# A change to a kernel

A Trainium2 kernel in Tile. Each change is traced through the code before it is run; then its result is given, and at the end why.

## The inputs

From the reference program:

~~~python
D_MODEL = 2048
BATCH = 1
SEQ = 512
DEPTH = 1
POOL_WINDOWS = (2, 4, 8, 16)
POOL_GROUPS = 4
POOL_GROUP_DIM = D_MODEL // 16
POOL_WIDTH = POOL_GROUPS * POOL_GROUP_DIM
GDN_HEAD_DIM = 128
GDN_HEADS = (3 * D_MODEL // 8) // GDN_HEAD_DIM
GDN_WIDTH = GDN_HEADS * GDN_HEAD_DIM
GDN_CONV = 4
GDN_CHUNK = 64
LRU_BLOCK_DIM = 128
LRU_WIDTH = D_MODEL - POOL_WIDTH - GDN_WIDTH
LRU_BLOCKS = LRU_WIDTH // LRU_BLOCK_DIM
LRU_CONV = 4
LRU_C = 8.0
IN_SIZES = (POOL_WIDTH, GDN_WIDTH, GDN_WIDTH, GDN_WIDTH, GDN_WIDTH, GDN_HEADS, GDN_HEADS, LRU_WIDTH, LRU_WIDTH)
IN_COLS = POOL_WIDTH + 4 * GDN_WIDTH + 2 * GDN_HEADS + 2 * LRU_WIDTH
D_FF = 3 * D_MODEL
FFN_CONV = 3
EPS = 1e-6
kernel_name = 'hymba_pool_gdn_rglru_convffn'
_drawn_inputs = setup_inputs
def setup_inputs(seed: int = 0) -> dict:
    key = jax.random.key(seed)
    ks = jax.random.split(key, 24)
    f32 = jnp.float32
    L = DEPTH
    nrm = lambda k, shape, sc: jax.random.normal(k, shape, f32) * sc
    gain = lambda k, shape: 1.0 + 0.02 * jax.random.normal(k, shape, f32)
    dt = jnp.exp(jax.random.uniform(ks[8], (L, GDN_HEADS), f32, np.log(1e-3), np.log(1e-1)))
    a0 = jax.random.uniform(ks[17], (L, LRU_WIDTH), f32, 0.9, 0.999) ** (1.0 / LRU_C)
    return {
        'x': nrm(ks[0], (BATCH, SEQ, D_MODEL), 1.0),
        'norm1_w': gain(ks[1], (L, D_MODEL)),
        'w_in': nrm(ks[2], (L, D_MODEL, IN_COLS), D_MODEL ** -0.5),
        'pool_w': nrm(ks[3], (L, POOL_GROUPS, POOL_GROUP_DIM, POOL_GROUP_DIM), POOL_GROUP_DIM ** -0.5),
        'pool_b': nrm(ks[4], (L, POOL_GROUPS, POOL_GROUP_DIM), 0.01),
        'pool_scale': 0.5 + 0.05 * jax.random.normal(ks[5], (L, POOL_WIDTH), f32),
        'gdn_conv_w': nrm(ks[6], (L, GDN_CONV, 3 * GDN_WIDTH), GDN_CONV ** -0.5),
        'gdn_a_log': jnp.log(jax.random.uniform(ks[7], (L, GDN_HEADS), f32, 1.0, 16.0)),
        'gdn_dt_bias': dt + jnp.log(-jnp.expm1(-dt)),
        'gdn_norm_w': gain(ks[9], (L, GDN_HEAD_DIM)),
        'lru_conv_w': nrm(ks[10], (L, LRU_CONV, LRU_WIDTH), LRU_CONV ** -0.5),
        'lru_conv_b': nrm(ks[11], (L, LRU_WIDTH), 0.01),
        'lru_wa': nrm(ks[12], (L, LRU_BLOCKS, LRU_BLOCK_DIM, LRU_BLOCK_DIM), LRU_BLOCK_DIM ** -0.5),
        'lru_ba': nrm(ks[13], (L, LRU_WIDTH), 0.01),
        'lru_wx': nrm(ks[14], (L, LRU_BLOCKS, LRU_BLOCK_DIM, LRU_BLOCK_DIM), LRU_BLOCK_DIM ** -0.5),
        'lru_bx': nrm(ks[15], (L, LRU_WIDTH), 0.01),
        'lru_lambda': jnp.log(a0 / (1.0 - a0)),
        'w_out': nrm(ks[16], (L, D_MODEL, D_MODEL), D_MODEL ** -0.5),
        'norm2_w': gain(ks[18], (L, D_MODEL)),
        'ffn_up': nrm(ks[19], (L, D_MODEL, 2 * D_FF), D_MODEL ** -0.5),
        'ffn_conv_w': nrm(ks[20], (L, FFN_CONV, D_FF), FFN_CONV ** -0.5),
        'ffn_down': nrm(ks[21], (L, D_FF, D_MODEL), D_FF ** -0.5),
        'final_norm_w': gain(ks[22], (D_MODEL,)),
    }
def setup_inputs(seed=0):
    import zlib
    import numpy as np
    out = dict(_drawn_inputs(seed))
    spreads = {}
    factors = {'norm1_w': 3.662,
     'pool_b': 64.0,
     'gdn_norm_w': 6.837,
     'lru_conv_b': 2.936,
     'lru_ba': 64.0,
     'lru_bx': 64.0,
     'norm2_w': 11.508,
     'final_norm_w': 7.944,
     'pool_scale': 6.437}
    for name, (base, spread) in spreads.items():
        noise = np.random.default_rng([zlib.crc32(name.encode()), seed]).standard_normal(out[name].shape)
        drawn = base * np.exp(spread * noise) if base else spread * noise
        out[name] = __import__('jax').numpy.asarray(drawn.astype(out[name].dtype))
    for name, factor in factors.items():
        out[name] = (out[name] * factor).astype(out[name].dtype)
    return out
~~~

## The kernel

This version passes the check below. Parts that the changes do not touch are left out, as marked.

~~~python
from contextlib import ExitStack
import numpy as np
import concourse.bass as bass
import concourse.tile as tile
from concourse import mybir
F32 = mybir.dt.float32
F32R = mybir.dt.float32r
BF16 = mybir.dt.bfloat16
I32 = mybir.dt.int32
AF = mybir.ActivationFunctionType
ALU = mybir.AluOpType
AX = mybir.AxisListType
PSUM = bass.MemoryType.PSUM
DRAM = bass.MemoryType.DRAM
P = 128
S = 512
D = 2048
KT = D // P
NC = S // P
H = 6
# ... lines 21 to 23 left out
NFF = 48
EPS = 1e-6
NT = 11
NW = 4
# ... lines 28 to 42 left out
UNITS = [(_k, _i, COL0[_k] + P * _i) for _k, _i in ORDER]
NU = len(UNITS)
KORDER = [0, 1, 2, 3] + [10 + i for i in range(6)] + [4 + i for i in range(6)]
HT, HK = S // 2, KT // 2
BLOCKS, SUMS = ["a11", "a12", "a22"], ["s3", "s1", "s2", "s4"]
DORD = [d + 8 * i for d in range(8) for i in range(2)]
G = 2
# ... lines 50 to 58 left out
class Body:
    def __init__(self, tc, io):
        self.tc, self.nc, self.io = tc, tc.nc, io
        self.now, self.cos, self.polling = 0.0, [], False
# ... lines 63 to 124 left out
        pt = self.aux.tile([P, S], F32, tag="aux", name=f"ps_{tag}")
# ... lines 126 to 133 left out
        ps = self.aux.tile([P, S], F32, tag="aux", name=f"{tag}_ps")
        for c in range(n):
            self.mm_s(ps[:, c * P:(c + 1) * P], rt[:, c:c + 1].broadcast_to([P, P]), self.ident)
        nc.scalar.copy(out=out, in_=ps[:, 0:n * P])
        self.rtok = rt
    def prep(self, src, name, pre="w"):
        nc = self.nc
        raw = self.wp.tile([P, 1024], F32, tag="raw", name=f"raw_{name}", bufs=3)
        nc.sync.dma_start(out=raw, in_=src)
        pool, n = (self.wp, NW) if pre == "w" else (self.wd, ND)
        hi = pool.tile([P, 1024], F32R, tag=pre + "hi", name=f"hi_{name}", bufs=n)
        lo = pool.tile([P, 1024], F32R, tag=pre + "lo", name=f"lo_{name}", bufs=n)
        nc.scalar.copy(out=hi, in_=raw)
        nc.vector.tensor_tensor(out=lo, in0=raw, in1=hi.bitcast(F32), op=ALU.subtract)
        return hi, lo
# ... lines 149 to 152 left out
    def mm3(self, ps, hi, lo, sl, a, b, start, stop):
        nc = self.nc
        nc.tensor.matmul(ps, hi[:, sl], a, start=start, stop=False)
        nc.tensor.matmul(ps, hi[:, sl], b, start=False, stop=False)
        nc.tensor.matmul(ps, lo[:, sl], a, start=False, stop=stop)
    def gemm(self, units, ah, al, before=None):
        for kt in range(KT):
# ... lines 160 to 162 left out
            for ps, wts in units:
                hi, lo = wts[kt // 8]
                self.mm3(ps, hi, lo, sl, ah[kt], al[kt], kt == 0, kt == KT - 1)
                self.step(3 * T_R)
    def prm(self, name, i=0):
        return self.prmt[:, COL[name] + i:COL[name] + i + 1]
    def square_into(self, ssum, x, pool, d, tag, bufs, eng):
# ... lines 170 to 173 left out
        sq = pool.tile([P, ssum.shape[1]], F32, tag=tag, name=f"sq{d}", bufs=bufs)
        nc.scalar.activation(sq, x, AF.Square)
        eng.tensor_tensor(out=ssum, in0=ssum, in1=sq, op=ALU.add)
    def split(self, x, n, name, scale=None):
        nc = self.nc
        h = self.ap_.tile([P, S], F32R, tag=f"ah{n}", name=f"{name}h{n}")
        l = self.ap_.tile([P, S], F32R, tag=f"al{n}", name=f"{name}l{n}")
        if scale is None:
            nc.scalar.copy(out=h, in_=x)
            nc.vector.tensor_tensor(out=l, in0=x, in1=h.bitcast(F32), op=ALU.subtract)
        else:
            nc.scalar.activation(h, x, AF.Copy, scale=scale)
            nc.vector.scalar_tensor_tensor(out=l, in0=x, scalar=scale, in1=h.bitcast(F32),
                                           op0=ALU.mult, op1=ALU.subtract)
        return h, l
    def run(self):
        tc, nc, io = self.tc, self.nc, self.io
        with ExitStack() as ctx:
            pool = lambda name, **k: ctx.enter_context(tc.tile_pool(name=name, **k))
            self.cp = cp = pool("const", bufs=1)
            self.sm = pool("small", bufs=1)
            self.wp = pool("wts", bufs=1)
            self.ap_ = pool("acts", bufs=1)
            self.mm = pool("mm", bufs=4, space=PSUM)
            self.aux = pool("aux", bufs=4, space=PSUM)
            self.dr = pool("scratch", bufs=1, space=DRAM)
            ctx.enter_context(tc.manual_schedule(engines=MANUAL))
            self.prmt = cp.tile([P, NPRM], F32, name="prmt")
            cst = cp.tile([P, 4, P], F32, name="cst")
            self.ident, self.upper, self.mask, self.ones = (cst[:, i, :] for i in range(4))
            self.cst = cst
            self.in_phase()
            self.out_phase()
    def psum(self, name):
        return self.mm.tile([P, S], F32, tag="mm", name=name)
    def auxt(self, name):
        return self.aux.tile([P, NC, P], F32, tag="aux", name=name)
    def tmp(self, name, shape=None, dt=F32):
        return self.tp.tile(shape or [P, S], dt, tag="t", name=name, bufs=NT)
    def parts(self, x, hi, lo):
        self.nc.scalar.copy(out=hi, in_=x)
        self.nc.vector.tensor_tensor(out=lo, in0=x, in1=hi.bitcast(F32), op=ALU.subtract)
    def in_phase(self):
        tc, nc, io = self.tc, self.nc, self.io
        with ExitStack() as ctx:
# ... lines 219 to 231 left out
            ssum = self.tmp("ssum1")
            psab = self.psum("psab")
            first = [self.psum("ps_f0"), self.psum("ps_f1")]
# ... lines 235 to 261 left out
            for kt in range(KT):
# ... lines 263 to 274 left out
                for u in range(2):
                    hi, lo = wts[u][kt // 8]
# ... lines 277 to 289 left out
            for n in range(2, NU):
                ps = self.psum(f"ps_u{n}")
                self.gemm([(ps, wts.pop(n))], ah, al)
                if n + 2 < NU:
                    wts[n + 2] = self.prep_unit(io["w_in"][n + 2], f"in{n + 2}")
                else:
                    out_w[n + 2 - NU] = [self.prep_half(io["w_out"][DORD[n + 2 - NU]], 0, f"o{n + 2 - NU}")]
# ... lines 297 to 303 left out
            for d in range(2):
                out_w[d].append(self.prep_half(io["w_out"][DORD[d]], 1, f"o{d}"))
            self.ah, self.al = [], []
            def take(kt):
                for n in range(len(self.ah), min(KT, kt + 3)):
# ... lines 309 to 312 left out
                    h, l = self.split(self.y[k], n, "y")
                    self.ah.append(h)
                    self.al.append(l)
# ... lines 316 to 318 left out
            self.out_w = [None, None] + [self.prep_unit(io["w_out"][DORD[d]], f"o{d}") for d in (2, 3)]
    def start(self, n, ps):
        kind, i, _ = UNITS[n]
# ... lines 322 to 339 left out
    def conv(self, x1, out, wname, i, K, bias=None):
        nc = self.nc
        w = lambda k: self.prm(wname, i * K + k)
        if bias is None:
            nc.scalar.activation(out, x1, AF.Copy, scale=w(K - 1))
        else:
            nc.scalar.activation(out, x1, AF.Identity, bias=bias, scale=w(K - 1))
        for d in range(1, K):
            nc.vector.scalar_tensor_tensor(out=out[:, d:], in0=x1[:, :S - d], scalar=w(K - 1 - d), in1=out[:, d:],
                                           op0=ALU.mult, op1=ALU.add)
    def gdn_gates(self, ssum, psab):
        nc, g1, io = self.nc, self.g1, self.io
        n = NC * H
        sel = g1.tile([P, 12], F32, name="sel")
        nc.sync.dma_start(out=sel, in_=io["sel"])
        hb = g1.tile([P, 2, H], F32, name="hb")
        nc.sync.dma_start(out=hb, in_=io["hb"].broadcast_to([P, 2, H]))
        abT = self.tmp("abT")
        nc.scalar.copy(out=abT, in_=psab)
        yield 1.5
        yield from self.token_rstd(ssum, g1, "n1", self.rstd)
        self.norm_ready = True
        pst = self.aux.tile([P, S], F32, tag="aux", name="ps_ab")
        for c in range(NC):
            nc.tensor.matmul(pst[:, c * 12:(c + 1) * 12], abT[:, c * P:(c + 1) * P], sel, start=True, stop=True)
            self.now += 0.43
# ... lines 366 to 368 left out
        t3 = lambda nm: g1.tile([P, NC, H], F32, name=nm)
        f2 = lambda t: t.rearrange("p c h -> p (c h)")
        beta, g, x, ea = t3("beta"), t3("g"), t3("gx"), g1.tile([P, 1, H], F32, name="ea")
        nc.vector.tensor_tensor(out=x, in0=ab[:, :, 0:H], in1=hb[:, 1:2, :].broadcast_to([P, NC, H]), op=ALU.add)
        nc.scalar.activation(beta, ab[:, :, H:2 * H], AF.Sigmoid)
        nc.scalar.activation(ea, hb[:, 0:1, :], AF.Exp)
        self.softplus(g1, f2(g), f2(x), n, "spg")
        nc.vector.scalar_tensor_tensor(out=g, in0=g, scalar=-1.0, in1=ea.broadcast_to([P, NC, H]),
                                       op0=ALU.mult, op1=ALU.mult)
        yield 17.0
        psg = self.aux.tile([P, S], F32, tag="aux", name="ps_g")
        nc.tensor.matmul(psg[:, 0:n], self.upper, f2(g), start=True, stop=True)
        nc.tensor.matmul(psg[:, n:2 * n], self.ones, f2(g), start=True, stop=True)
        self.now += 0.9
        G = g1.tile([P, 2, NC, H], F32, name="G")
        nc.vector.tensor_copy(G.rearrange("p a c h -> p (a c h)"), psg[:, 0:2 * n])
        eG = g1.tile([P, 2, NC, H], F32, name="eG")
        nc.scalar.activation(eG.rearrange("p a c h -> p (a c h)"), G.rearrange("p a c h -> p (a c h)"), AF.Exp)
        eD = t3("eD")
        nc.vector.tensor_tensor(out=eD, in0=G[:, 1], in1=G[:, 0], op=ALU.subtract)
# ... lines 389 to 391 left out
        self.gg, self.G, self.eGl, self.eG, self.neG, self.eD, self.beta = g, G[:, 0], eG[:, 1], eG[:, 0], neG, eD, beta
# ... lines 393 to 396 left out
    def gdn_front(self, kind, h, ps):
# ... lines 398 to 422 left out
        sq = self.tmp(f"sq_{kind}{h}", [P, NC, P])
        ss = gp.tile([P, NC], F32, tag=f"ss_{kind}", name=f"ss_{kind}{h}", bufs=2)
        for c in range(NC):
            nc.scalar.activation(sq[:, c, :], tok[:, c, :], AF.Square, accum_out=ss[:, c:c + 1])
        nc.vector.tensor_scalar(ss, ss, EPS, None, op0=ALU.add)
# ... lines 428 to 436 left out
            at = gp.tile([P, NC, P], F32, tag="at", name=f"at{h}", bufs=2)
# ... lines 438 to 453 left out
        for c in range(NC):
            nc.vector.scalar_tensor_tensor(out=ft[:, c, :], in0=pg[:, c, :], scalar=self.G[:, c, h:h + 1],
                                           in1=self.mask, op0=ALU.subtract, op1=ALU.min)
# ... lines 457 to 463 left out
        nc.scalar.copy(out=kbT, in_=pk)
# ... lines 465 to 474 left out
    def gdn_pair(self, p):
# ... lines 476 to 489 left out
        for j in range(31):
# ... lines 491 to 494 left out
            nc.gpsimd.tensor_tensor(out=tl[:, j + 1:32, 0:j + 1], in0=tl[:, j + 1:32, 0:j + 1], in1=t,
                                    op=ALU.subtract)
# ... lines 497 to 513 left out
    def tri_inverse(self, h, LT, T, TT):
        nc = self.nc
        for lev in (32, 64):
            px = self.auxt(f"ps_x{h}_{lev}")
            for c in range(NC):
                self.mm_s(px[:, c, :], LT[:, c, :], T[:, c, :])
            X = self.tmp(f"X{h}_{lev}", [P, NC, P])
            nc.scalar.copy(out=X, in_=px)
            yield 5.0
            py = self.auxt(f"ps_yt{h}_{lev}")
# ... lines 524 to 535 left out
    def gdn_scan(self, h):
# ... lines 537 to 539 left out
        TT, at, kbT, bv, kd, qT = hd["TT"], hd["at"], hd["kbT"], hd["bv"], hd["kd"], hd["q"]
        o = self.tmp(f"o{h}", [P, NC, P])
        mo = gp.tile([P, NC], F32, tag="mo", name=f"mo{h}", bufs=2)
        sq = self.tmp(f"sqo{h}", [P, NC, P])
        st = None
        small = lambda tag, nm: self.tp.tile([P, P], F32, tag=tag, name=nm, bufs=3 if tag == "st" else 2)
        for c in range(NC):
            if c == 0:
                r = bv[:, 0, :]
            else:
                a = self.auxt(f"ps_s{h}_{c}")
                self.mm_s(a[:, 0, :], kbT[:, c, :], st)
                self.mm_s(a[:, 1, :], qT[:, c * P:(c + 1) * P], st)
                r = small("r", f"r{h}_{c}")
                nc.vector.scalar_tensor_tensor(out=r, in0=a[:, 0, :], scalar=self.neG[:, c, h:h + 1], in1=bv[:, c, :],
                                               op0=ALU.mult, op1=ALU.add)
                o1 = small("o1", f"o1{h}_{c}")
                nc.scalar.activation(o1, a[:, 1, :], AF.Copy, scale=self.eG[:, c, h:h + 1])
                yield Y1
            b = self.auxt(f"ps_v{h}_{c}")
            self.mm_s(b[:, 0, :], TT[:, c, :], r)
            vn = small("vn", f"vn{h}_{c}")
            nc.scalar.copy(out=vn, in_=b[:, 0, :])
            yield Y2
            if c < NC - 1:
                d = self.auxt(f"ps_d{h}_{c}")
                self.mm_s(d[:, 0, :], kd[:, c, :], vn)
                st2 = small("st", f"st{h}_{c}")
                if c == 0:
                    nc.vector.tensor_copy(st2, d[:, 0, :])
                else:
                    nc.vector.scalar_tensor_tensor(out=st2, in0=st, scalar=self.eGl[:, c, h:h + 1], in1=d[:, 0, :],
                                                   op0=ALU.mult, op1=ALU.add)
                st = st2
            po = self.auxt(f"ps_o{h}_{c}")
# ... lines 575 to 577 left out
            else:
                nc.vector.tensor_tensor(out=o[:, c, :], in0=po[:, 0, :], in1=o1, op=ALU.add)
            nc.scalar.activation(sq[:, c, :], o[:, c, :], AF.Square, accum_out=mo[:, c:c + 1])
# ... lines 581 to 585 left out
        nc.vector.tensor_scalar(mo, mo, EPS, None, op0=ALU.add)
# ... lines 587 to 595 left out
        nc.scalar.activation(yt, pt.rearrange("p c d -> p (c d)"), AF.Copy, scale=self.prm("gnw"))
# ... lines 597 to 613 left out
    def lru_front(self, b, ps):
        nc, io = self.nc, self.io
        wl = self.tmp(f"wl{b}", [P, 2, P])
        nc.sync.dma_start(out=wl, in_=io["w_lru"][:, :, b, :])
        x1 = self.evac(ps, f"xr{b}")
        xc = self.tmp(f"xc{b}")
        self.conv(x1, xc, "lcw", b, 4, bias=self.prm("lcb", b))
        w2 = self.tmp(f"w2_{b}", [P, 2, 2 * P], F32R)
        self.parts(wl.rearrange("p a c -> p (a c)"), w2[:, 0, :], w2[:, 1, :])
        xh, xl = self.tmp(f"xch{b}", dt=F32R), self.tmp(f"xcl{b}", dt=F32R)
        self.parts(xc, xh, xl)
        yield 12.0
        gates = []
        for gi, bn in enumerate(("lba", "lbx")):
            pg = self.aux.tile([P, S], F32, tag="aux", name=f"ps_l{b}_{gi}")
            self.mm3(pg, w2[:, 0, :], w2[:, 1, :], slice(gi * P, gi * P + P), xh, xl, True, True)
            self.now += 3 * T_R
            t = self.tmp(f"lg{b}_{gi}")
            nc.scalar.activation(t, pg, AF.Sigmoid, bias=self.prm(bn, b))
            gates.append(t)
# ... lines 634 to 636 left out
        nc.scalar.activation(a, r, AF.Exp, scale=self.sc[:, b:b + 1])
        nc.scalar.activation(r, r, AF.Tanh, scale=self.nsc[:, b:b + 1])
        a2 = self.tmp(f"la2{b}")
        nc.gpsimd.tensor_tensor(out=a2, in0=a, in1=a, op=ALU.mult)
        nc.vector.scalar_tensor_tensor(out=a2, in0=a2, scalar=1.0, in1=r, op0=ALU.add, op1=ALU.mult)
# ... lines 642 to 645 left out
        nc.vector.tensor_tensor_scan(out=hh, data0=a, data1=i, initial=0.0, op0=ALU.mult, op1=ALU.add)
# ... lines 647 to 657 left out
    def pool_mixer(self, g, ps):
        nc = self.nc
        win = WINS[g]
        wp = self.tmp(f"wp{g}", [P, P])
        nc.sync.dma_start(out=wp, in_=self.io["w_pool"][:, g, :])
        u = self.evac(ps, f"u{g}")
        s, k = u, 1
        while k < win:
            s2 = self.tmp(f"pl{g}_{k}")
            nc.scalar.copy(out=s2[:, :k], in_=s[:, :k])
            nc.vector.tensor_tensor(out=s2[:, k:], in0=s[:, k:], in1=s[:, :S - k], op=ALU.add)
            s, k = s2, 2 * k
        d = self.tmp(f"pd{g}")
        nc.vector.scalar_tensor_tensor(out=d, in0=s, scalar=1.0 / win, in1=u, op0=ALU.mult, op1=ALU.subtract)
        nc.vector.tensor_tensor(out=d[:, :win], in0=s[:, :win], in1=self.rcnt[:, g, :win], op=ALU.mult)
        nc.vector.tensor_tensor(out=d[:, :win], in0=d[:, :win], in1=u[:, :win], op=ALU.subtract)
        w2 = self.tmp(f"wp2_{g}", [P, 2, P], F32R)
        self.parts(wp, w2[:, 0, :], w2[:, 1, :])
        dh, dl = self.tmp(f"pdh{g}", dt=F32R), self.tmp(f"pdl{g}", dt=F32R)
        self.parts(d, dh, dl)
        yield 9.0
        pp = self.aux.tile([P, S], F32, tag="aux", name=f"ps_p{g}")
        self.mm3(pp, w2[:, 0, :], w2[:, 1, :], slice(0, P), dh, dl, True, True)
        self.now += 3 * T_R
        y = self.gp.tile([P, S], F32, tag=("kT", "ft")[g % 2], name=f"y_pool{g}", bufs=2)
        nc.vector.tensor_scalar(y, pp, self.prm("pb", g), self.prm("psc", g), op0=ALU.add, op1=ALU.mult)
        self.y[g] = y
    def out_phase(self):
        tc, nc, io = self.tc, self.nc, self.io
        with ExitStack() as ctx:
# ... lines 688 to 707 stand in the diff
            self.forms = {f: [None] * HK for f in BLOCKS + SUMS}
            free = [f"{t}{n}" for n in range(KT) for t in ("ah", "al")]
            tt = nc.vector.tensor_tensor
            st = {}
            def act_tile(name, shape):
                return self.ap_.tile(shape, F32R, tag=free.pop(0), name=name)
            def sums(p):
# ... lines 715 to 721 stand in the diff
                tt(out=t[:, 2, :], in0=t[:, 1, :], in1=a11, op=ALU.subtract)
                tt(out=t[:, 3, :], in0=t[:, 2, :], in1=a12, op=ALU.add)
                tt(out=t[:, 0, :], in0=a11, in1=a21, op=ALU.subtract)
            def split_sums(p):
                t = st.pop(p)
                if p < HK - 2:
                    fh, fl = (ep.tile([P, 4, HT], F32R, tag=f"ea{2 * p + i}", name=f"fs{i}_{p}") for i in range(2))
                    nc.scalar.copy(out=fh, in_=t)
                    tt(out=fl, in0=t, in1=fh.bitcast(F32), op=ALU.subtract)
                    for i, f in enumerate(SUMS):
                        self.forms[f][p] = fh[:, i, :], fl[:, i, :]
                    return
                for n in range(2):
                    fh, fl = (act_tile(f"fs{i}_{p}_{n}", [P, 2, HT]) for i in range(2))
                    nc.scalar.copy(out=fh, in_=t[:, 2 * n:2 * n + 2, :])
                    tt(out=fl, in0=t[:, 2 * n:2 * n + 2, :], in1=fh.bitcast(F32), op=ALU.subtract)
                    for i in range(2):
                        self.forms[SUMS[2 * n + i]][p] = fh[:, i, :], fl[:, i, :]
            def split_block(x, h, l, d):
                nc.scalar.activation(h, x, AF.Copy, scale=self.prm("n2", d))
                nc.vector.scalar_tensor_tensor(out=l, in0=x, scalar=self.prm("n2", d), in1=h.bitcast(F32),
# ... lines 743 to 764 stand in the diff
                out_done(d, ps)
                squares(d, nc.gpsimd)
                if d >= HK:
                    sums(d - HK)
                    if d - HK < HK - 2:
                        split_sums(d - HK)
            def norm2():
                yield 5.0
                yield from self.token_rstd(ssum, g2, "n2", rstd)
            for n in range(2):
                finished(n, self.first_out[n])
            wts = self.out_w
            wts += [[] for _ in range(KT - len(wts))]
            half = lambda n, i: wts[n].append(self.prep_half(io["w_out"][DORD[n]], i, f"o{n}"))
            for n in range(2, KT - 2):
                ps = self.psum(f"ps_o{n}")
                self.gemm([(ps, wts[n])], self.ah, self.al)
                if n + 2 < KT - 2:
                    half(n + 2, 0)
                    half(n + 2, 1)
                elif n + 2 == KT - 2:
                    half(KT - 2, 0)
                    half(KT - 1, 0)
                else:
                    half(KT - 2, 1)
                    half(KT - 1, 1)
                if n < KT - 3:
                    finished(n, ps)
            up = UpProjection(self, ep, rstd)
            ctx.enter_context(tc.manual_schedule(engines={mybir.EngineType.DVE, mybir.EngineType.Activation,
                                                          mybir.EngineType.Pool}))
            def during(kt):
                if kt == 0:
                    finished(KT - 3, ps)
                elif kt == 2:
                    split_sums(HK - 2)
                elif kt == 3:
                    up.load(up.LEAD)
                p = {4: 0, 5: 1, 7: 2, 8: 3, 10: 4, 11: 5, 13: 6}.get(kt)
                if p is not None:
                    first_block(p)
                    second_blocks(p)
                if kt in (9, 12):
                    up.split(1 if kt == 9 else 2)
            last = [self.psum(f"ps_o{n}") for n in (KT - 2, KT - 1)]
            self.gemm([(last[i], wts[KT - 2 + i]) for i in range(2)], self.ah, self.al, before=during)
            for i in range(2):
                out_done(DORD[KT - 2 + i], last[i])
            first_block(HK - 1)
            up.split(3)
            sums(HK - 1)
            split_sums(HK - 1)
# ... lines 817 to 862 stand in the diff
            r3 = g2.tile([P, 2, HS], F32, tag="rstd", name="rstd3")
            pts, norm_row = {}, {}
            AFTER = 9
            def sums(t, parts, last=False):
                first = t not in pts
                if first:
                    pts[t] = self.mm.tile([P, S], F32, tag="mm", name=f"ps_n3_{t}")
                for i, q in enumerate(parts):
                    for c in range(HS // P):
                        nc.tensor.matmul(pts[t][:, c:c + 1], q[:, c * P:(c + 1) * P], self.ones[:, 0:1],
                                         start=first and i == 0 and c == 0, stop=last and i == len(parts) - 1,
                                         skip_group_check=True)
                        self.now += 0.21
            def finish(t, late):
                sl = slice(t * HS, (t + 1) * HS)
                for d in range(ND_, KT):
                    nc.scalar.activation(acc[d][:, sl], acc[d][:, sl], AF.Copy, scale=self.prm("nf", d))
                yield 4.0 if t == 0 else 0.5
                n = HS // P
                sums(t, late[-2:] + [s3[:, t, :]], last=True)
                pt = pts[t]
                ms = g2.tile([P, n], F32, tag=f"ms{n}", name=f"ms3_{t}", bufs=2)
                nc.vector.tensor_scalar(ms, pt[:, 0:n], 1.0 / D, EPS, op0=ALU.mult, op1=ALU.add)
# ... lines 886 to 888 left out
                ps = self.aux.tile([P, S], F32, tag="aux", name=f"n3_ps{t}")
                for c in range(n):
                    self.mm_s(ps[:, c * P:(c + 1) * P], rt[:, c:c + 1].broadcast_to([P, P]), self.ident)
                nc.scalar.copy(out=r3[:, t, :], in_=ps[:, 0:HS])
                norm_row[t] = ps
            def scale(t, e):
                sl = slice(t * HS, (t + 1) * HS)
                a = acc[e][:, sl]
                if e < ND_:
                    nc.vector.scalar_tensor_tensor(out=a, in0=a, scalar=self.prm("nf", e), in1=norm_row[t][:, 0:HS],
                                                   op0=ALU.mult, op1=ALU.mult)
                else:
                    nc.gpsimd.tensor_tensor(out=a, in0=a, in1=r3[:, t, :], op=ALU.mult)
                if e % 2:
                    nc.sync.dma_start(out=io["outT"][:, e - 1:e + 1, sl], in_=acc2[e // 2][:, :, sl])
            for t in range(2):
                sl = slice(t * HS, (t + 1) * HS)
                late, ps8, n8 = [], {}, 8 if t == 0 else 0
                def part(d, i):
                    hi, lo = wl[d // 8][i]
                    wsl = slice((d % 8) * P, (d % 8) * P + P)
                    self.mm3(ps8[d][:, :HS], hi, lo, wsl, gh[j0 + i][:, sl], gl[j0 + i][:, sl], i == 0, i == G - 1)
                    self.step(3 * T_R * HS / S)
                def parts(ds):
                    for d in ds:
                        pl, tag = (self.mm, "mm") if d % 2 else (self.aux, "aux")
                        ps8[d] = pl.tile([P, S], F32, tag=tag, name=f"ps_e{t}_{d}")
                        part(d, 0)
                    for d in ds:
                        for i in range(1, G):
                            part(d, i)
                        a = acc[d][:, sl]
                        nc.vector.tensor_tensor(out=a, in0=a, in1=ps8[d][:, :HS], op=ALU.add)
                        q = self.ap_.tile([P, HS], F32, tag=("ah", "al")[t] + str(d), name=f"sq3_{t}_{d}")
                        if d == 0:
                            nc.scalar.activation(s3[:, t, :], a, AF.Square)
                            continue
                        nc.scalar.activation(q, a, AF.Square)
                        if d < KT - NP[t]:
                            nc.gpsimd.tensor_tensor(out=s3[:, t, :], in0=s3[:, t, :], in1=q, op=ALU.add)
                        else:
                            late.append(q)
                            if len(late) > 2:
                                sums(t, late[-3:-2])
                        if t == 1 and d > AFTER:
                            self.ensure(lambda: 0 in norm_row)
                            scale(0, d - AFTER - 1)
                            if d - AFTER - 1 + ND_ < KT:
                                scale(0, d - AFTER - 1 + ND_)
                if n8:
                    parts(range(n8))
                for d in range(n8, KT):
                    parts([d])
                if t == 1:
                    for e in range(KT - AFTER - 1, ND_):
                        scale(0, e)
                self.spawn(finish(t, late))
            self.ensure(lambda: not self.cos)
            for e in (0, 1, 10, 2, 3, 11, 4, 5, 12, 6, 7, 13, 8, 9, 14, 15):
                scale(1, e)
class UpProjection:
    SLOT = {"b11": 0, "t1": 3, "b22": 4, "b21": 5, "t2": 6, "t3": 8, "t4": 9}
    ACT_FORM = {"b22": "s4", "b11": "a11", "t3": "s3", "t1": "s1", "t2": "s2", "b21": "a12", "t4": "a22"}
    CHAIN = {"b11": ("ra", (0, 0)), "t1": ("ra", (1, 0)), "t2": ("ra", (1, 1)), "t4": ("ra", (0, 1)),
             "b22": ("rb", (1, 1)), "t3": ("rb", (1, 0)), "b21": ("rc", (0, 1))}
    NEXT = {"b11": "t1", "t1": "t2", "t2": "t4", "b22": "t3"}
    TAG = {"ra": ("raw", 3), "rb": ("r1", 2), "rc": ("r3", 1)}
    BANK = {"b22": "z", "t1": "z", "b11": "x", "b21": "x", "t2": "y", "t3": "y", "t4": "y"}
    LAG, LEAD = 3, 7
    def __init__(self, body, ep, rstd):
        self.b, self.nc, self.ep, self.rstd = body, body.nc, ep, rstd
        self.slots = sorted(((1 if (j, f) == (1, "b11") else 7 * j + o, j, f)
                             for j in range(NFF) for f, o in self.SLOT.items()))
        self.raw, self.parts, self.bank, self.st = {}, {}, {}, {}
        self.todo, self.gd = {}, {}
        self.n_load = self.n_split = 0
    def block(self, j, f):
        g, i = self.CHAIN[f][1]
        return self.b.io["w_up"][j, g][:, 8 * i:8 * i + 8, :].rearrange("p k c -> p (k c)")
    def load(self, n):
        while self.n_load < min(n, len(self.slots)):
            _, j, f = self.slots[self.n_load]
            self.n_load += 1
            if f in ("b22", "b11", "b21"):
                r = self.CHAIN[f][0]
                tag, bufs = self.TAG[r]
                pool = self.b.wp if tag == "raw" else self.ep
                t = pool.tile([P, 1024], F32, tag=tag, name=f"{r}{j}", bufs=bufs)
                self.nc.sync.dma_start(out=t, in_=self.block(j, f))
                self.raw[j, r] = t
    def split(self, n):
        nc, wp = self.nc, self.b.wp
        while self.n_split < min(n, len(self.slots)):
            _, j, f = self.slots[self.n_split]
            self.n_split += 1
            raw = self.raw[j, self.CHAIN[f][0]]
            hi = wp.tile([P, 1024], F32R, tag="whi", name=f"hi_{f}_{j}", bufs=NW)
            lo = wp.tile([P, 1024], F32R, tag="wlo", name=f"lo_{f}_{j}", bufs=NW)
            nc.scalar.copy(out=hi, in_=raw)
            nc.vector.tensor_tensor(out=lo, in0=raw, in1=hi.bitcast(F32), op=ALU.subtract)
            self.parts[j, f] = hi, lo
            if f in self.NEXT:
                nc.gpsimd.dma_start(out=raw, in_=self.block(j, self.NEXT[f]), accum_op=ALU.add)
    def product(self, j, f):
        nc, b = self.nc, self.b
        k = self.BANK[f]
        first = (j, k) not in self.bank
        if first:
            pool, tag = (b.aux, "aux") if k == "z" else (b.mm, "mm")
            self.bank[j, k] = pool.tile([P, S], F32, tag=tag, name=f"ps_{k}{j}")
        ps = self.bank[j, k][:, 0:HT]
        hi, lo = self.parts.pop((j, f))
        for kt in range(HK):
            sl = slice(kt * P, kt * P + P)
            ta, tb = b.forms[self.ACT_FORM[f]][kt]
            st, en = first and kt == 0, kt == HK - 1
            mm = lambda w, x, s, e: nc.tensor.matmul(ps, w[:, sl], x, start=s, stop=e, skip_group_check=True)
            mm(hi, ta, st, False)
            mm(hi, tb, False, False)
            mm(lo, ta, False, en)
        b.step(8 * 0.36)
    def stage(self, j, f):
        nc, ep, b = self.nc, self.ep, self.b
        x, y, z = (self.bank.get((j, k)) for k in "xyz")
        ps = lambda t: t[:, 0:HT]
# ... lines 1014 to 1020 stand in the diff
        s = self.st[j]
# ... lines 1022 to 1028 stand in the diff
            tt(out=s["gv"][:, 1, 0:HT], in0=ps(z), in1=s["v"], op=ALU.subtract)
        elif f == "t3":
            gv = s["gv"]
            tt(out=s["u3"], in0=s["p1"], in1=ps(y), op=ALU.add)
            tt(out=gv[:, 1, HT:S], in0=s["z1"], in1=s["u3"], op=ALU.subtract)
            at(1, lambda: tt(out=gv[:, 1, :], in0=gv[:, 1, :], in1=self.rstd, op=ALU.mult))
# ... lines 1035 to 1041 stand in the diff
            def gelu():
                nc.scalar.activation(h[:, 1, :], h[:, 1, :], AF.Gelu_apprx_tanh)
            def mul():
                tt(out=gv[:, 1, :], in0=gv[:, 1, :], in1=h[:, 1, :], op=ALU.mult)
                self.gd[j] = b.dr.tile([P, S], F32, name=f"g{j}")
            at(1, conv)
            at(2, gelu)
# ... lines 1049 to 1066 stand in the diff
    ch = lambda v: v.reshape(-1, P).T
    r = {}
    x = a["x"][0]
    r["x"] = c(x)
    r["xT"] = c(x.reshape(S, KT, P).transpose(2, 1, 0))
    w = a["w_in"][0].reshape(KT, P, -1)
    r["w_in"] = c(np.stack([w[:, :, c0:c0 + P].transpose(1, 0, 2) for _, _, c0 in UNITS]))
    r["w_ab"] = c(w[:, :, A0:A0 + 12].transpose(1, 0, 2))
    wo = a["w_out"][0].reshape(KT, P, KT, P)[np.array(KORDER)]
    r["w_out"] = c(wo.transpose(2, 1, 0, 3))
    r["w_up"] = c(a["ffn_up"][0].reshape(KT, P, 2, NFF, P).transpose(3, 2, 1, 0, 4))
    r["w_down"] = c(a["ffn_down"][0].reshape(NFF, P, D))
    r["w_lru"] = c(np.stack([a["lru_wa"][0], a["lru_wx"][0]]).transpose(2, 0, 1, 3))
    r["w_pool"] = c(a["pool_w"][0].transpose(1, 0, 2))
    taps = lambda v: v.reshape(v.shape[0], -1, P).transpose(2, 1, 0).reshape(P, -1)
    cols = {"gcw": taps(a["gdn_conv_w"][0]), "lcw": taps(a["lru_conv_w"][0]), "lcb": ch(a["lru_conv_b"][0]),
            "lba": ch(a["lru_ba"][0]), "lbx": ch(a["lru_bx"][0]), "lam": ch(a["lru_lambda"][0]),
            "pb": ch(a["pool_b"][0]), "psc": ch(a["pool_scale"][0]), "gnw": ch(a["gdn_norm_w"][0]),
            "fcw": taps(a["ffn_conv_w"][0]), "n2": ch(a["norm2_w"][0]),
            "nf": ch(a["final_norm_w"])}
    r["n1"] = c(ch(a["norm1_w"][0]))
    r["prm"] = c(np.concatenate([cols[n] for n, _ in _W], axis=1))
    r["hb"] = c(np.stack([a["gdn_a_log"][0], a["gdn_dt_bias"][0]])[None])
    i = np.arange(P)
    up = i[None, :] >= i[:, None]
    r["cst"] = c(np.stack([np.eye(P), up, np.where(up, 0.0, -1e30), np.ones((P, P))]).astype(np.float32)
# ... lines 1093 to 1099 left out
def kernel(**inputs):
# ... lines 1101 to 1103 left out
    arrays, io = {}, {}
    for name, v in _layout(inputs).items():
        arrays[f"in_{name}"] = v
        io[name] = nc.dram_tensor(f"in_{name}", v.shape, mybir.dt.from_np(v.dtype), kind="ExternalInput").ap()
    io["outT"] = nc.dram_tensor("outT", (P, KT, S), F32, kind="ExternalOutput").ap()
    with tile.TileContext(nc, schedule_with_timeline_sim=True) as tc:
        Body(tc, io).run()
# ... lines 1111 to 1113 left out
~~~

## The check

Each version is built for the chip and then run in the instruction-level simulator with its race detector on. The run must end, and the outputs must be finite and agree with the reference within bounds. A version can fail by a data race, a semaphore race, a deadlock, NaN or inf, wrong values, a read of memory that it has not written, or a refusal by the build. The simulator fills memory that was never written with NaN and refuses most reads of bytes that still belong to an earlier tile. Tile gives a tile its slot at its first write; tiles of one tag take their slots in the order in which the code first writes them, while other ready work may be reordered; a deadlock over slots is found when the kernel is built.

## Change 1, to the kernel above

~~~diff
--- before.py
+++ after.py
@@ -688,20 +688,12 @@
             pool = lambda name, **k: ctx.enter_context(tc.tile_pool(name=name, **k))
             g2 = pool("g2", bufs=1)
             ep = self.ep = pool("ffn", bufs=1)
-            def acc_tiles(src, nm):
-                acc, acc2 = [], []
-                for d in range(0, KT, 2):
-                    t = ep.tile([P, 2, S], F32, tag=f"acc{d}", name=f"{nm}{d}")
-                    nc.sync.dma_start(out=t, in_=src(d))
-                    acc2.append(t)
-                    acc += [t[:, 0, :], t[:, 1, :]]
-                return acc, acc2
             xp = []
             for p in range(HK):
                 t = ep.tile([P, 2, S], F32, tag=f"acc{2 * p}", name=f"xp{p}")
                 nc.sync.dma_start(out=t, in_=io["xT"].rearrange("q (i k) s -> q k i s", i=2)[:, p])
                 xp.append(t)
-            acc = lambda d: xp[d % HK][:, d // HK, :]
+            res = lambda d: xp[d % HK][:, d // HK, :]
             x1d = self.dr.tile([P, KT, S], F32, name="x1d")
             ssum = g2.tile([P, S], F32, tag="ssum", name="ssum2")
             rstd = g2.tile([P, S], F32, tag="rstd", name="rstd2")
@@ -715,7 +707,7 @@
                 big = p == HK - 1
                 xs = ep.tile([P, 2, S], F32, tag="acc12" if big else "r3", name=f"xs{p}")
                 for i in range(2):
-                    nc.scalar.activation(xs[:, i, :], acc(p + 8 * i), AF.Copy, scale=self.prm("n2", p + 8 * i))
+                    nc.scalar.activation(xs[:, i, :], res(p + 8 * i), AF.Copy, scale=self.prm("n2", p + 8 * i))
                 t = st[p] = ep.tile([P, 4, HT], F32, tag="acc8" if big else "r1", name=f"st{p}", bufs=1 if big else 2)
                 a11, a21, a12, a22 = xs[:, 0, 0:HT], xs[:, 0, HT:S], xs[:, 1, 0:HT], xs[:, 1, HT:S]
                 tt(out=t[:, 1, :], in0=a21, in1=a22, op=ALU.subtract)
@@ -743,22 +735,22 @@
                                                op0=ALU.mult, op1=ALU.subtract)
             def first_block(p):
                 t = act_tile(f"fa_{p}", [P, 2, HT])
-                split_block(acc(p)[:, 0:HT], t[:, 0, :], t[:, 1, :], p)
+                split_block(res(p)[:, 0:HT], t[:, 0, :], t[:, 1, :], p)
                 self.forms["a11"][p] = t[:, 0, :], t[:, 1, :]
             def second_blocks(p):
                 h, l = (act_tile(f"fb{i}_{p}", [P, S]) for i in range(2))
-                split_block(acc(p + 8), h, l, p + 8)
+                split_block(res(p + 8), h, l, p + 8)
                 self.forms["a12"][p] = h[:, 0:HT], l[:, 0:HT]
                 self.forms["a22"][p] = h[:, HT:S], l[:, HT:S]
             def out_done(d, ps):
-                tt(out=acc(d), in0=acc(d), in1=ps, op=ALU.add)
-                nc.gpsimd.dma_start(out=x1d[:, d, :], in_=acc(d))
+                tt(out=res(d), in0=res(d), in1=ps, op=ALU.add)
+                nc.gpsimd.dma_start(out=x1d[:, d, :], in_=res(d))
             def squares(d, eng, tag="r1", bufs=2):
                 if d == 0:
-                    nc.scalar.activation(ssum, acc(d), AF.Square)
+                    nc.scalar.activation(ssum, res(d), AF.Square)
                     return
                 sq = ep.tile([P, S], F32, tag=tag, name=f"sq{d}", bufs=bufs)
-                nc.scalar.activation(sq, acc(d), AF.Square)
+                nc.scalar.activation(sq, res(d), AF.Square)
                 eng.tensor_tensor(out=ssum, in0=ssum, in1=sq, op=ALU.add)
             def finished(n, ps):
                 d = DORD[n]
@@ -817,46 +809,77 @@
             second_blocks(HK - 1)
             def last_squares():
                 for i in range(2):
-                    squares(DORD[KT - 2 + i], nc.vector, ("acc10", "acc6")[i], 1)
+                    squares(DORD[KT - 2 + i], nc.vector, ("acc10", "acc2")[i], 1)
                 self.spawn(norm2())
             up.todo[1] = [last_squares]
-            gd = up.run()
+            NS = len(up.slots)
+            acc, acc2 = [None] * KT, [None] * (KT // 2)
+            gh, gl, wd, graw = {}, {}, {}, {}
+            chunks = [(0, 1), (0, 0)] + [(j0, i) for j0 in range(G, NFF, G) for i in range(2)]
+            first = [12, 13, 14, 15, 8, 9, 10, 11, 6, 7, 0, 1, 2, 3, 4, 5]
+            def acc_load(d):
+                t = acc2[d // 2] = ep.tile([P, 2, S], F32, tag=f"acc{d}", name=f"accd{d}")
+                nc.sync.dma_start(out=t, in_=x1d[:, d:d + 2, :])
+                acc[d:d + 2] = t[:, 0, :], t[:, 1, :]
+            def g_load(j0):
+                graw[j0] = ep.tile([P, G, S], F32, tag="r3", name=f"graw{j0}")
+                for i in range(G):
+                    nc.sync.dma_start(out=graw[j0][:, i, :], in_=up.gd[j0 + i])
+            def g_split(j):
+                j0, i = j // G * G, j % G
+                odd = j0 // G % 2
+                t = ep.tile([P, 2, S], F32R, tag=("r1", f"ea{i}")[odd], name=f"gs{j}", bufs=(2, 1)[odd])
+                self.parts(graw[j0][:, i, :], t[:, 0, :], t[:, 1, :])
+                gh[j], gl[j] = t[:, 0, :], t[:, 1, :]
+            raws = {}
+            def w_load(c):
+                j0, i = chunks[c]
+                for k in range(G):
+                    t = raws[c, k] = self.wp.tile([P, 1024], F32, tag="raw", name=f"raw_d{c}_{k}", bufs=3)
+                    nc.sync.dma_start(out=t, in_=io["w_down"][j0 + k][:, 1024 * i:1024 * i + 1024])
+            def w_split(c, k):
+                hi, lo = (self.wp.tile([P, 1024], F32R, tag=t, name=f"{t}_d{c}_{k}", bufs=NW) for t in ("whi", "wlo"))
+                self.parts(raws.pop((c, k)), hi, lo)
+                wd.setdefault(c, []).append((hi, lo))
+            for k, fn in ((25, lambda: acc_load(12)), (24, lambda: acc_load(14)), (9, lambda: w_load(0)),
+                          (6, lambda: g_load(0)), (5, lambda: acc_load(6)), (3, lambda: w_split(0, 0)),
+                          (3, lambda: acc_load(8)), (2, lambda: g_split(0)), (2, lambda: w_split(0, 1)),
+                          (1, lambda: g_split(1)), (1, lambda: w_load(1)), (0, lambda: acc_load(10))):
+                up.todo.setdefault(NS - k, []).append(fn)
+            for e, d in ((1, 0), (3, 2), (4, 4)):
+                up.todo.setdefault(NS + e, []).append(lambda d=d: acc_load(d))
+            for i in range(NS):
+                up.slot(i)
             self.ensure(lambda: not self.cos)
-            gh, gl = {}, {}
-            def load_g(j):
-                q = j // G % 2
-                raw = ep.tile([P, S], F32, tag=f"ea{2 + j % 2}", name=f"graw{j}")
-                nc.sync.dma_start(out=raw, in_=gd[j])
-                t = ep.tile([P, 2, S], F32R, tag=("r1", f"ea{j % 2}")[q], name=f"gs{j}", bufs=(2, 1)[q])
-                nc.scalar.copy(out=t[:, 0, :], in_=raw)
-                nc.vector.tensor_tensor(out=t[:, 1, :], in0=raw, in1=t[:, 0, :].bitcast(F32), op=ALU.subtract)
-                gh[j], gl[j] = t[:, 0, :], t[:, 1, :]
-            def down_weights(j0, i):
-                return [self.prep(io["w_down"][j][:, 1024 * i:1024 * i + 1024], f"d{j}_{i}")
-                        for j in range(j0, j0 + G)]
-            for j in range(G):
-                load_g(j)
-            wd = down_weights(0, 0)
-            acc, acc2 = acc_tiles(lambda d: x1d[:, d:d + 2, :], "accd")
-            for j0 in range(0, NFF - G, G):
-                for d in range(KT):
-                    if d == 0:
-                        nxt = down_weights(j0, 1)
-                        for j in range(j0 + G, j0 + 2 * G):
-                            load_g(j)
-                    if d == 8:
-                        wd = nxt
-                        nxt = down_weights(j0 + G, 0)
-                    ps = self.aux.tile([P, S], F32, tag="aux", name=f"ps_d{j0}_{d}")
+            n = 0
+            for c, (j0, half) in enumerate(chunks[:-2]):
+                ds = first[8 * (c % 2):8 * (c % 2) + 8] if c < 2 else range(8 * half, 8 * half + 8)
+                for i, d in enumerate(ds):
+                    if n % 2 == 0 and c < 2:
+                        up.slot(NS + n // 2)
+                    n += 1
+                    if i == 0 and c > 0:
+                        w_load(c + 1)
+                    if i == 1 and c % 2 == 0:
+                        g_load(j0 + G)
+                    if i in (4, 5):
+                        w_split(c + 1, i - 4)
+                    if i in (6, 7) and c % 2 == 0:
+                        g_split(j0 + G + i - 6)
+                    pl, tag = (self.mm, "mm") if d % 2 else (self.aux, "aux")
+                    ps = pl.tile([P, S], F32, tag=tag, name=f"ps_d{j0}_{d}")
                     wsl = slice((d % 8) * P, (d % 8) * P + P)
-                    for i in range(G):
-                        hi, lo = wd[i]
-                        self.mm3(ps, hi, lo, wsl, gh[j0 + i], gl[j0 + i], i == 0, i == G - 1)
+                    for k in range(G):
+                        hi, lo = wd[c][k]
+                        self.mm3(ps, hi, lo, wsl, gh[j0 + k], gl[j0 + k], k == 0, k == G - 1)
                     self.step(3 * G * T_R)
                     nc.vector.tensor_tensor(out=acc[d], in0=acc[d], in1=ps, op=ALU.add)
-                wd = nxt
+            c = len(chunks) - 1
+            w_load(c)
+            for k in range(G):
+                w_split(c, k)
             j0 = NFF - G
-            wl = [wd, down_weights(j0, 1)]
+            wl = [wd[c - 1], wd[c]]
             HS = S // 2
             NP, ND_ = (2, 6), 10
             s3 = g2.tile([P, 2, HS], F32, tag="ssum", name="ssum3")
@@ -1014,7 +1037,7 @@
         tt = nc.vector.tensor_tensor
         at = lambda d, fn: self.todo.setdefault(self.now + d, []).append(fn)
         if f == "b11":
-            e = ep.tile([P, 4, HT], F32, tag=f"acc{2 * (j % 2)}", name=f"e{j}")
+            e = ep.tile([P, 4, HT], F32, tag=f"acc{6 * (1 - j % 2)}", name=f"e{j}")
             self.st[j] = {"p1": e[:, 0, :], "z1": e[:, 1, :], "v": e[:, 2, :], "u3": e[:, 3, :]}
             nc.scalar.copy(out=e[:, 0, :], in_=ps(x))
             return
@@ -1022,7 +1045,7 @@
         if f == "t1":
             nc.scalar.copy(out=s["z1"], in_=ps(z))
         elif f == "b21":
-            s["gv"] = ep.tile([P, 2, S], F32, tag=f"acc{4 + 2 * (j % 2)}", name=f"gv{j}")
+            s["gv"] = ep.tile([P, 2, S], F32, tag=f"acc{4 + 6 * (1 - j % 2)}", name=f"gv{j}")
             nc.scalar.copy(out=s["gv"][:, 0, 0:HT], in_=ps(x))
         elif f == "t2":
             tt(out=s["v"], in0=s["p1"], in1=ps(y), op=ALU.add)
@@ -1035,7 +1058,7 @@
         elif f == "t4":
             gv = s["gv"]
             tt(out=gv[:, 0, HT:S], in0=s["p1"], in1=ps(y), op=ALU.add)
-            h = ep.tile([P, 2, S], F32, tag=f"acc{8 + 2 * (j % 2)}", name=f"h{j}")
+            h = ep.tile([P, 2, S], F32, tag=f"acc{2 + 6 * (1 - j % 2)}", name=f"h{j}")
             def conv():
                 tt(out=h[:, 0, :], in0=gv[:, 0, :], in1=self.rstd, op=ALU.mult)
                 b.conv(h[:, 0, :], h[:, 1, :], "fcw", j, 3)
@@ -1049,18 +1072,16 @@
             at(3, mul)
             at(4, lambda: nc.sync.dma_start(out=self.gd[j], in_=gv[:, 1, :]))
             del self.st[j]
-    def run(self):
-        n = len(self.slots)
-        for self.now in range(n + 5):
-            self.load(self.now + self.LEAD + 1)
-            self.split(self.now + self.LAG + 1)
-            for fn in self.todo.pop(self.now, []):
-                fn()
-            if self.now < n:
-                _, j, f = self.slots[self.now]
-                self.product(j, f)
-                self.stage(j, f)
-        return self.gd
+    def slot(self, now):
+        self.now = now
+        self.load(now + self.LEAD + 1)
+        self.split(now + self.LAG + 1)
+        for fn in self.todo.pop(now, []):
+            fn()
+        if now < len(self.slots):
+            _, j, f = self.slots[now]
+            self.product(j, f)
+            self.stage(j, f)
 def _layout(inputs):
     c = np.ascontiguousarray
     a = {k: np.asarray(v) for k, v in inputs.items()}
~~~

### Trace

1. Hunks in order.
   - `acc_tiles` goes away, and the lambda `acc` becomes `res`.
   - `last_squares` moves a scratch from tag acc6 to acc2.
   - `up.run()` becomes `up.slot(i)` calls plus a todo table. New helpers are `acc_load` (acc tags), `g_load` (r3), `g_split` (r1, ea0, ea1), `w_load` (raw) and `w_split` (whi, wlo).
   - The down loop goes by chunks, with PSUM tiles in mm and aux by turns.
   - The tags of e, gv and h are permuted.
   - `run` becomes `slot`.

2. Names. `res` stands in `sums`, `first_block`, `second_blocks`, `out_done` and `squares`, all of which the diff prints. `acc` and `acc2` become lists that `acc_load` fills in place; `acc[d:d+2] = ...` puts two views into two places. The tail reads `acc[d]`, `acc2[e // 2]`, `gh[j0 + i]` and `wl[d // 8][i]`, and all have the same form as before. `half` was a lambda, last called in the output loop, and no closure keeps it. The table's lambdas hold constants or `d=d`. Nothing is left unbound.

3. Slot numbers. `NS` = 48*7 = 336. Sorted positions: b11_0 is 0, b11_1 is 1, t1_0 is 2, b22_0 is 3, b21_0 is 4, t2_0 is 5, t3_0 is 6, t4_0 is 7. For later j, b11 is 7j-2, b21 is 7j+3, t3 is 7j+5, t4 is 7j+7. The last ones: b11_47 at 327, t4_46 at 329, b21_47 at 332, t2_47 at 333, t3_47 at 334, t4_47 at 335.

4. Are the deferred actions of j=47 still run? Those of `t4` fall at 336 (conv), 337 (gelu), 338 (mul) and 339 (the store of g47). `up.slot(NS + n // 2)` runs at n = 0, 2, ..., 14, which gives 336 to 343. The old loop ended at 340, and nothing is scheduled beyond 340. Covered.

5. Permuted tags. Even j: e in acc6, gv in acc10, h in acc8. Odd j: e in acc0, gv in acc4, h in acc2. At slot 0, e0 takes acc6 from xp3, whose readers are all issued earlier. At slot 1, `last_squares` runs before b11_1's stage; its scratches take acc10 (xp5) and acc2 (xp1), while it reads `res(7)` and `res(15)`, both in xp7, tag acc14. gv0 comes to acc10 at slot 4 and h1 to acc2 later, after the squares and adds. st7 sits in acc8 and is split before slot 0, ahead of h0 at slot 8. In the middle, gv_j lives from 7j+3 to its store at 7j+11, and gv_{j+2} starts at 7j+17. No tag has two live tiles.

6. Accumulator loads, each against the last reader of its slot.
   - acc12 at 311: xs7, long dead.
   - acc14 at 312: xp7, read last at slot 1.
   - acc6 at 331: e46, whose p1 is read at 329.
   - acc8 at 333: h46, whose mul ran at 332.
   - acc10 at 336: gv46, whose store was issued at 333.
   - acc0 at 337: e47, read at 335.
   - acc2 at 339: h47, mul at 338.
   - acc4 at 340: gv47, store at 339.
   
   At 339 `acc_load(2)` stands first in the list, before the g47 store, but that store reads acc4. The source `x1d` is a tracked tile, written in full by `out_done` before slot 0. The Trainium skill's page "DMA: Bandwidth & Descriptors" warns that a DMA reading what another wrote must wait on its completion semaphore; Tile adds that wait for a tracked tile.

7. Is an accumulator used before its load? Chunk 0 goes 12, 13, 14, 15, 8, 9, 10, 11; acc10 is loaded at n=0 and used at n=6. Chunk 1 goes 6, 7, 0 to 5; acc0 is loaded at n=2 and used at n=10, acc2 loaded at n=6 and used at n=12, acc4 loaded at n=8 (slot 340) and used at n=14. Every load precedes.

8. Raw slots (3). ra47 is loaded at 320. t4_46 is split at 326 and t4_47 at 332. `w_load(0)` at 327 takes the slots of ra45 and ra46, both free. `w_load(1)` at 335 takes ra47's and raw_d0_0's, the latter split at 333. At c=1, i=0, `w_load(2)` follows the splits of chunk 1 at c=0, i=4 and 5. In steady state the same distance holds. The last `w_load(47)` comes after the splits of 46 at c=45.

9. whi and wlo (4 each). The last up split is position 335, made at 332. `w_split(0, 0)` at 333 takes the slot of 332, whose product is issued. (0,1) at 334 takes that of 333; (1,0) and (1,1) in chunk 0 take 334 and 335. `w_split(2, k)` at c=1 takes chunk 0's, already consumed. At the end chunk 47 takes chunk 45's slots, and 46 stays live for `wl`. Exactly four pairs, with no cycle.

10. Gate data. rc47 in r3 is split at 329, and graw0 takes r3 at 330. r1's last occupants rb46 and rb47 are split at 325 and 331; gs0 and gs1 come at 334 and 335. graw2 at c=0, i=1 follows the split of 1. gs2 and gs3 at i=6, 7 go into ea0 and ea1, which held `fs` forms of p=0; the last product is 335, earlier on TensorE. At c=2, gs4 and gs5 take r1 after chunk 1 used gs0 and gs1. At c=44, `g_load(46)` reads `gd[46]` and `gd[47]`; `gd[47]` exists since slot 338 and is stored at 339. 46//2 = 23 is odd, so ea again, and the tail finds them.

11. Indexing. `chunks` has 2 + 23*2 = 48 entries. Chunk 0 is (0, 1), columns 1024 on, matched by d = 8 to 15; chunk 1 is (0, 0), matched by d = 0 to 7. c runs 0 to 45, ending at (44, 1). `wl` gets (46, 0) and (46, 1). Each (j, d) pair is summed once, so the result equals the old sum up to rounding order.

12. PSUM. Even d take aux, odd d take mm, four banks each, each tile a whole bank with `start` at k=0. The up banks of j=47 are read in stages up to 335; the closures run at 336 and later touch no PSUM. The Trainium skill's "PSUM — Partial Sum Buffer" has the starting matmul clear the bits of its bank; no other group is open in that bank, since live tiles do not share one.

13. Space and operands. Every tag of the new helpers existed already with 4096-byte tiles: graw is [P,2,512], the size of rc, gs is [P,2,512], the size of rb. The copies, subtractions and DMAs are the kinds used before; no GpSimd or DMA operand is in PSUM.

14. Weighing. The riskiest new access is `acc_load(2)` and `acc_load(4)` while j=47 is still finishing; `at(3, mul)` at 338 and the store at 339 close both. No fault remains on the printed lines, so the forecast is that it passes.

Verdict before the run: it passes the check (chance of passing: 91 in 100).

### Result

The version passed the check. It also gave the right result on a Trainium2 chip.

## Why change 1 passed

A near version deadlocked:

~~~text
DeadlockException: Deadlock detected!
Tile sq15_6465 (needed by I-6466, InstActivation from kernel.py::753) is waiting for a slot of tag 'acc6' of pool 'ffn' (bufs=1); all of that tag's slots are held by e0_6456.
Tile rb2_6746 (needed by I-6747, InstDMACopy from kernel.py::1000) is waiting for a slot of tag 'r1' of pool 'ffn' (bufs=2); all of that tag's slots are held by rb0_6253, rb1_6495.
If the tiles on a line above must be live at the same time, raise bufs= for their tag or give some of them another tag.
  line 1130, in kernel: with tile.TileContext(nc, schedule_with_timeline_sim=True) as tc:
~~~

From that version to this one:

~~~diff
--- before.py
+++ after.py
@@ -810,5 +810,5 @@
             def last_squares():
                 for i in range(2):
-                    squares(DORD[KT - 2 + i], nc.vector, ("acc10", "acc6")[i], 1)
+                    squares(DORD[KT - 2 + i], nc.vector, ("acc10", "acc2")[i], 1)
                 self.spawn(norm2())
             up.todo[1] = [last_squares]
~~~

The tightest place is slot 1. At slot 0 `stage` handles `b11` of j=0 and writes `e0`, now under `acc{6 * (1 - j % 2)}`, that is acc6. Its parts are still read afterwards: `p1` by `t4` at slot 7. `up.todo[1] = [last_squares]` comes between, and its two scratches need tags whose holders have finished.

`("acc10", "acc2")` meets that. acc10 held xp5 and is next wanted by `gv0` at slot 4. acc2 held xp1 and is next wanted by `h1`, first written after `t4` of j=1 at slot 14. The squares read xp7, in acc14.

The near version put the second scratch in acc6. Its message names exactly this: `sq15` waits for acc6, held by `e0`. The tag has one slot, and `sq15` is written before the reads that would release `e0`. The `rb2` line is likely a knock-on: the engines under `manual_schedule` stop at `sq15`, so the remaining splits that read `rb0` and `rb1` (for `rb0` the one of `t3`, written at slot 3) do not come.

Before the change, `e0` used acc0 and acc6 was first wanted by `gv1` at slot 10, so acc6 was safe for the scratch.

The deciding rule, one slot for the tag, first writes in code order and the engines under `manual_schedule` kept in written order, comes from the check's text, the message and the code. The near version gives no program, so nothing of it reaches a chip. This version was right on the chip.

The trace in hindsight. The forecast was right. Step 5 decided it: it puts `e0` in acc6 at slot 0, the scratches in acc10 and acc2 at slot 1, and the later tiles of those tags after them. It did not say that acc6 would deadlock there, and step 14 ranked other accesses as riskiest.

Step 3 is false in "t3 is 7j+5": the position is 7j+6 for j = 0 to 46 (6 for j=0, 13 for j=1, 328 for j=46). Only j=47, at 334, fits the quoted formula. Nothing later used it; the 325 and 331 of step 10 are right.

The pass settles the slot rotations of steps 8 to 10 and the accumulator loads of step 6. No step rested on left-out lines.

To carry over. When a change permutes the tags of single-slot tiles in a software pipeline, place every one-off scratch that borrows such a tag on the new timeline, and check that the tag's holder at that slot has had its last read written before it.
